# A change to a kernel

A Trainium2 kernel in raw Bass. Each change is traced through the code before it is run; then its result is given, and at the end why.

## The inputs

From the reference program:

~~~python
D_MODEL = 1024
BATCH = 1
SEQ = 1024
DEPTH = 1
DEC_BATCH = 1
DEC_SEQ = 64
PAST_LEN = 1024
CHUNK = 64
Q_BLOCK = 128
MIX_WIDTH = D_MODEL // 2
H_A = 4
DV_A = MIX_WIDTH // H_A
DK_A = DV_A // 2
QK_A = H_A * DK_A
GATE_RANK = 16
GATE_TAU = 16.0
H_B = 8
DH_B = MIX_WIDTH // H_B
N_BRANCH = 2
N_GROUPS = 4
EXPERTS_PER_GROUP = 8
N_EXPERTS = N_GROUPS * EXPERTS_PER_GROUP
TOP_K = 2
D_EXPERT = D_MODEL // 2
MOE_BLOCK = 128
RMS_EPS = 1e-6
SPLIT_POINTS = (QK_A, 2 * QK_A, 2 * QK_A + MIX_WIDTH, 2 * QK_A + 2 * MIX_WIDTH,
                2 * QK_A + 2 * MIX_WIDTH + GATE_RANK, 2 * QK_A + 3 * MIX_WIDTH + GATE_RANK,
                2 * QK_A + 4 * MIX_WIDTH + GATE_RANK, 2 * QK_A + 5 * MIX_WIDTH + GATE_RANK)
IN_WIDTH = 2 * QK_A + 5 * MIX_WIDTH + GATE_RANK + N_BRANCH * D_MODEL
kernel_name = 'gla_stickbreak_hmoe_stream_step'
_drawn_inputs = setup_inputs
def setup_inputs(seed: int = 0) -> dict:
    key = jax.random.key(seed)
    ks = jax.random.split(key, 24)
    f32 = jnp.float32
    def nrm(k, shape, scale):
        return jax.random.normal(k, shape, f32) * scale
    return {
        'x_prompt': nrm(ks[0], (BATCH, SEQ, D_MODEL), 1.0),
        'x_sample': nrm(ks[1], (DEC_BATCH, DEC_SEQ, D_MODEL), 1.0),
        'state_gla': nrm(ks[2], (DEPTH, DEC_BATCH, H_A, DK_A, DV_A), 0.5),
        'cache_sb_k': nrm(ks[3], (DEPTH, DEC_BATCH, PAST_LEN, H_B, DH_B), 1.0),
        'cache_sb_v': nrm(ks[4], (DEPTH, DEC_BATCH, PAST_LEN, H_B, DH_B), 1.0),
        'norm_mix_gain': 1.0 + nrm(ks[5], (DEPTH, D_MODEL), 0.02),
        'w_in': nrm(ks[6], (DEPTH, D_MODEL, IN_WIDTH), D_MODEL ** -0.5),
        'w_gla_gate_up': nrm(ks[7], (DEPTH, GATE_RANK, QK_A), GATE_RANK ** -0.5),
        'b_gla_gate': nrm(ks[8], (DEPTH, QK_A), 0.02),
        'gla_norm_gain': 1.0 + nrm(ks[9], (DEPTH, DV_A), 0.02),
        'w_branch': nrm(ks[10], (DEPTH, N_BRANCH, MIX_WIDTH, D_MODEL), MIX_WIDTH ** -0.5),
        'w_out': nrm(ks[11], (DEPTH, D_MODEL, D_MODEL), D_MODEL ** -0.5),
        'norm_ffn_gain': 1.0 + nrm(ks[12], (DEPTH, D_MODEL), 0.02),
        'w_router_group': nrm(ks[13], (DEPTH, D_MODEL, N_GROUPS), D_MODEL ** -0.5),
        'b_router_group': nrm(ks[14], (DEPTH, N_GROUPS), 0.01),
        'w_router_expert': nrm(ks[15], (DEPTH, D_MODEL, N_EXPERTS), D_MODEL ** -0.5),
        'b_router_expert': nrm(ks[16], (DEPTH, N_EXPERTS), 0.01),
        'w_exp_gate': nrm(ks[17], (DEPTH, N_EXPERTS, D_MODEL, D_EXPERT), D_MODEL ** -0.5),
        'w_exp_up': nrm(ks[18], (DEPTH, N_EXPERTS, D_MODEL, D_EXPERT), D_MODEL ** -0.5),
        'w_exp_down': nrm(ks[19], (DEPTH, N_EXPERTS, D_EXPERT, D_MODEL), D_EXPERT ** -0.5),
        'norm_final_gain': 1.0 + nrm(ks[20], (D_MODEL,), 0.02),
    }
def setup_inputs(seed=0):
    import zlib
    import numpy as np
    out = dict(_drawn_inputs(seed))
    spreads = {}
    factors = {'b_gla_gate': 6.45,
     'b_router_group': 4.42,
     'b_router_expert': 3.395,
     'norm_final_gain': 25.504,
     'gla_norm_gain': 3.158,
     'cache_sb_k': 2.791}
    for name, (base, spread) in spreads.items():
        noise = np.random.default_rng([zlib.crc32(name.encode()), seed]).standard_normal(out[name].shape)
        drawn = base * np.exp(spread * noise) if base else spread * noise
        out[name] = __import__('jax').numpy.asarray(drawn.astype(out[name].dtype))
    for name, factor in factors.items():
        out[name] = (out[name] * factor).astype(out[name].dtype)
    return out
~~~

## The kernel

This version passes the check below. Parts that the changes do not touch are left out, as marked.

~~~python
from contextlib import ExitStack
import numpy as np
import concourse.bass as bass
from concourse import mybir
P = 128
D = 1024
SEQ, DEC, PAST = 1024, 64, 1024
TILES = (SEQ + DEC + P - 1) // P
PROMPT_TILES = SEQ // P
ROWS = TILES * P
SAMPLE = TILES - 1
KD = D // P
MIX = D // 2
H_A, DV = 4, 128
DK = 64
# ... lines 16 to 20 left out
GROUPS, PER_GROUP, EXPERTS = 4, 8, 32
ROUTES = GROUPS + EXPERTS
FF = D // 2
EPS = 1e-6
N = 512
# ... lines 26 to 30 left out
ASSIGNED = 2 * (SEQ + DEC)
BLOCKS = EXPERTS + ASSIGNED // P
# ... lines 33 to 38 left out
I32 = mybir.dt.int32
# ... lines 40 to 53 left out
    def __init__(self, engine, sem, start=0):
        self.engine, self.sem, self.start, self.count = engine, sem, start, 0
# ... lines 56 to 68 left out
def constants_pool(pool, s, iota, tri, made, done):
# ... lines 70 to 84 left out
    for where, op, fill, base, step, mult in selects:
        pool.affine_select(out=where, in_=where, compare_op=op, fill=fill, base=base, pattern=[[step, P]],
                           channel_multiplier=mult).then_inc(done, 1)
    pool.iota(iota[:, 0:EXPERTS], pattern=[[1, EXPERTS]], base=0, channel_multiplier=0).then_inc(done, 1)
    pool.iota(iota[:, EXPERTS:], pattern=[[1, GROUPS]], base=0, channel_multiplier=0).then_inc(done, 1)
    pool.iota(s.assignment[:], pattern=[[P, TILES], [0, 2]], base=0, channel_multiplier=1).then_inc(done, 1)
def constants_vector(dve, s, iota, tri, done, cast):
    dve.wait_ge(done, 9)
# ... lines 93 to 97 left out
    dve.tensor_scalar(s.tri_mid[0:64, :], tri[0:64, :], -1 / GATE_TAU, None, ALU.add).then_inc(cast, 1)
    dve.tensor_copy(s.tri_mid[64:P, :], tri[64:P, :]).then_inc(cast, 1)
def mix_in(nc, s, io):
    SLICES, STAGES, BANKS = 12, 3, 2
# ... lines 102 to 219 left out
        at = ended["prep", m]
# ... lines 221 to 224 left out
        at = ended["z", u]
# ... lines 226 to 230 left out
        before = (pair - 1) * UNITS_PAIR
# ... lines 232 to 240 left out
        at = ended["gate", b]
# ... lines 242 to 247 left out
        before = ended["mix", t - 1] if t else ended["ends",] + 4.0
# ... lines 249 to 258 left out
    with ExitStack() as ctx:
        sb = lambda name, shape, dt=F32: ctx.enter_context(nc.sbuf_tensor(name, shape, dt))
# ... lines 261 to 311 left out
        p_bank = ctx.enter_context(nc.psum_tensor("p_bank", [P, BANKS, N], F32))
# ... lines 313 to 400 left out
        def _(sp):
# ... lines 402 to 425 left out
            for _, kind, *what in sp_steps:
# ... lines 427 to 437 left out
                else:
# ... lines 439 to 477 left out
                    elif kind == "state_out":
                        (t,) = what
                        j, out = (1, io["gla_sample"]) if t == SAMPLE else (0, io["gla_prompt"])
                        rows = out.rearrange("a b h k v -> (a b h) k v")
                        sp.wait_ge(stated, t + 1)
                        for g in range(G):
                            for v in range(2):
                                sp.dma_start(rows[2 * g + v], state[v * DK:(v + 1) * DK, j, g]).then_inc(state_out, 16)
# ... lines 486 to 496 left out
        def slice_high(act, n):
            act.wait_ge(w_loaded[n % SLICES], 16 * (n // SLICES + 1))
            cols = slice_columns(n)
            act.activation(w_hi[:, n % SLICES, cols], w_raw[:, n % SLICES, cols], ACT.Copy).then_inc(w_high, 1)
        def ht_high_part(act, t):
            act.wait_ge(x_turned, t + 1)
            n = DEC if t == SAMPLE else P
            act.activation(ht_hi[:, :, t * P:t * P + n], turned_x[t % 2][:, :, 0:n], ACT.Copy).then_inc(ht_high, 1)
        @block.scalar
        def _(act):
# ... lines 507 to 527 left out
            for _, kind, *what in act_steps:
# ... lines 529 to 545 left out
                elif kind == "prep_high":
# ... lines 547 to 549 left out
                    act.activation(qk_hi[:, first * P:(first + n) * P], t_bank[:, prep_turn[m] % 2, 0:n * P],
                                   ACT.Copy).then_inc(qk_high, 1)
# ... lines 552 to 574 left out
                elif kind == "turned":
# ... lines 576 to 582 left out
                    for v in range(2):
                        rows = slice(v * DK, (v + 1) * DK)
                        act.activation(turned_q[rows, t % 2, v], blocks[rows, 0:G], ACT.Copy).then_inc(turned_out, 1)
                    act.activation(turned_k[:, t % 2], blocks[:, G:2 * G], ACT.Copy).then_inc(turned_out, 1)
# ... lines 587 to 598 left out
                else:
                    pair, part = what
                    act.wait_ge(attended, 2 * (pair * UNITS_PAIR + (UNITS_PAIR - 1 if part else FULL)) + 2)
                    if part == 0:
                        if pair:
                            act.wait_ge(o_stored, 16 * pair)
                        act.activation(o_nat[:, 0:PROMPT_TILES].rearrange("p t (h d) -> p h t d", d=DH),
                                       o_bank[:].rearrange("p h (t d) -> p h t d", d=DH), ACT.Copy).then_inc(o_moved, 1)
                    else:
                        act.activation(o_nat[:, SAMPLE].rearrange("p (h d) -> p h d", d=DH), o_bank[:, :, 0:DH],
                                       ACT.Copy).then_inc(o_moved, 1)
        def evacuate(dve, g):
            dve.wait_ge(product, g + 1)
            pos, t = groups[g]
            if ORDER[pos] == RANKS:
                if t == 2:
# ... lines 615 to 618 left out
                    dve.tensor_tensor(out, p_bank[0:RANK, g % BANKS, 0:DEC], out, ALU.add).then_inc(evacuated, 1)
# ... lines 620 to 626 left out
            if t == SAMPLE:
# ... lines 628 to 630 left out
                dve.tensor_tensor(out, p_bank[0:DEC, g % BANKS], out, ALU.add).then_inc(evacuated, 1)
# ... lines 632 to 642 left out
        def _(dve):
# ... lines 644 to 672 left out
            for _, kind, *what in dve_steps:
# ... lines 674 to 695 left out
                elif kind == "bias":
# ... lines 697 to 700 left out
                    dve.tensor_tensor(gate[:, at:at + width], gate_bank(b)[:, 0:width],
                                      bias[:].rearrange("p a n -> p (a n)")[:, 0:width], ALU.add).then_inc(biased, 1)
# ... lines 703 to 757 left out
                elif kind == "reduce":
                    (t,) = what
                    dve.wait_ge(squared_o, t + 1)
                    dve.tensor_reduce(stat_o[:, 0, t], square_o[:].rearrange("p (h v) -> p h v", v=DV), X,
                                      ALU.add).then_inc(summed_sq, 1)
                elif kind == "rescale":
# ... lines 764 to 767 left out
                    dve.tensor_tensor(normed_o[:].rearrange("p (h v) -> p h v", v=DV),
                                      o_bank[:, t % 2].rearrange("p (h v) -> p h v", v=DV),
                                      stat_o[:, 2, t].unsqueeze(2).to_broadcast([P, H_A, DV]), ALU.mult).then_inc(scaled_o, 1)
# ... lines 771 to 779 left out
        def _(pool):
# ... lines 781 to 790 left out
            for _, kind, *what in pool_steps:
# ... lines 792 to 805 left out
                elif kind == "root":
                    (t,) = what
                    pool.wait_ge(summed_sq, t + 1)
                    pool.tensor_scalar(stat_o[:, 1, t], stat_o[:, 0, t], 1.0 / DV, EPS, ALU.mult, ALU.add).then_inc(rooted_o, 1)
# ... lines 810 to 834 left out
        def multiply(pe, g, k):
# ... lines 836 to 845 left out
            if ORDER[pos] == RANKS and t == 2:
                out, rows = p_bank[:, g % BANKS, 0:P], rows_of(SAMPLE)
                pe.matmul(out, w_hi[:, j, 0:P], ht_hi[:, k, rows], start=(k == 0), stop=False)
                last = pe.matmul(out, w_lo[:, j, 0:P], ht_hi[:, k, rows], start=False, stop=(k == KD - 1))
            elif t == SAMPLE:
                out, rows = p_bank[:, g % BANKS], rows_of(SAMPLE)
                pe.matmul(out, ht_hi[:, k, rows], w_hi[:, j], start=(k == 0), stop=False)
                last = pe.matmul(out, ht_hi[:, k, rows], w_lo[:, j], start=False, stop=(k == KD - 1))
            elif ORDER[pos] == RANKS:
                width = width_of(g)
                out, rows = p_bank[:, g % BANKS, 0:width], slice(t * N, t * N + width)
# ... lines 857 to 859 left out
            else:
                out, rows = p_bank[:, g % BANKS], rows_of(t)
# ... lines 862 to 869 left out
        def _(pe):
# ... lines 871 to 881 left out
            for kind, *what in pe_steps:
# ... lines 883 to 894 left out
                elif kind == "z":
# ... lines 896 to 911 left out
                    for h, rows in enumerate(heads):
                        last = pe.matmul(z_bank[:, h, 0:n * P], qk_lo[rows, q], qk_hi[rows, keys], start=False,
# ... lines 914 to 919 left out
                elif kind == "turn":
# ... lines 921 to 925 left out
                    for j in range(unit(u)[3]):
                        last = pe.transpose(t_bank[:, turn_no % 2, j * P:(j + 1) * P], beta[:, u % 2, h, j * P:(j + 1) * P],
                                            s.ident[:])
# ... lines 929 to 956 left out
                elif kind == "gla_turn":
# ... lines 958 to 963 left out
                    for j in range(4):
                        last = pe.transpose(t_bank[:, t % 2, j * P:(j + 1) * P], qkvr[:, t % 2, j * P:(j + 1) * P], s.ident[:])
# ... lines 966 to 1026 left out
def expert_piece(s, io, j, expert):
    return s.expert_raw[:, j], io["w_experts"][bass.ds(expert * (6 * P) + j * P, P), :]
def merge(nc, s, io, sb, sem, banks, link):
# ... lines 1030 to 1053 left out
    both = sb("both", [P, EXPERTS], BF16)
    place, picked = sb("place", [P, EXPERTS]), sb("picked", [P, 2, EXPERTS])
    slot_f = sb("slot_f", [P, 2, 2])
    slot = sb("slot", [P, TILES, 2], I32)
    late_slot, late_f = sb("late_slot", [P, TILES, 2], I32), sb("late_f", [P, TILES, 2])
    late_pick = m_b[:, 0:2 * TILES * EXPERTS].rearrange("p (c e) -> p c e", e=EXPERTS)
    empty = sb("empty", [P, 2 * (BLOCKS + 1)])
    entry = sb("entry", [P, TILES, 2, 2])
    odds, pair, total = sb("odds", [P, 2, GROUPS]), sb("pair", [P, 2]), sb("total", [P, 1])
    blocks_i, blocks_f = sb("blocks_i", [P, EXPERTS], I32), sb("blocks_f", [P, 4, EXPERTS])
    behind = m[0:1, 0:(BLOCKS + 1 - EXPERTS) * EXPERTS].rearrange("p (b e) -> p b e", e=EXPERTS)
    owner_f = sb("owner_f", [1, BLOCKS + 1])
    y = banks[:, 0:4].rearrange("p (w b) n -> p w (b n)", w=2)
    turn = banks[:, 4:6].rearrange("p b (k c) -> p (b k) c", c=P)
    out = banks[:, 6:8].rearrange("p b n -> p (b n)")
# ... lines 1069 to 1088 left out
    def load_tile(sp, t, kind, sample=False):
        if kind == "o":
            sp.dma_start(o_nat[:], io["mixed"][bass.ds(t * P, P), :]).then_inc(o_in, 16)
        elif kind == "gates":
            sp.dma_start(gates[:], io["projected"][bass.ds(t * P, P), COL_GATES:MAIN]).then_inc(gates_in, 16)
        else:
            src = io["x_rows"] if sample else io["x_prompt"]
            sp.dma_start(x_t[:], src[bass.ds(t * P, P), :]).then_inc(x_in, 16)
    def feed(sp, t, gates_next=True, o_after=True, output=True, x_next="prompt"):
# ... lines 1098 to 1103 left out
        if output:
            sp.wait_ge(x_done, t)
            sp.dma_start(io["x_mid"][bass.ds((t - 1) * P, P), :], x_new[:]).then_inc(x_stored, 16)
# ... lines 1107 to 1109 left out
            sp.dma_start(io["h_mid"][bass.ds((t - 1) * P, P), :], h_new[:]).then_inc(h_stored, 16)
# ... lines 1111 to 1124 left out
        feed(sp, 0, output=False)
# ... lines 1126 to 1131 left out
        feed(sp, SAMPLE, gates_next=False, o_after=False, x_next="sample")
        feed(sp, SAMPLE + 1, gates_next=False, o_after=False, x_next=None)
    def first_branch(pe, which):
        for k in range(which * KD // 2, (which + 1) * KD // 2):
            first, final = k % 4 == 0, k % 4 == 3
            pe.wait_ge(w_split, k + 1)
            for n in range(D // N):
                cols = slice(n * N, (n + 1) * N)
# ... lines 1140 to 1143 left out
    def branch(pe, which):
        for n in range(D // N):
            cols = slice(n * N, (n + 1) * N)
# ... lines 1147 to 1152 left out
    def turned(pe, source):
        for k in range(KD):
            last = pe.transpose(turn[:, k], source[:, k * P:(k + 1) * P], s.ident[:])
        return last
    def output_half(pe, n):
        cols = slice(n * N, (n + 1) * N)
# ... lines 1159 to 1241 left out
    def h_evac(act, t):
        act.wait_ge(h_turned_s, t + 1)
        act.activation(h_turned[:], turn[:], ACT.Copy).then_inc(h_out, 1)
    def chance(act, t):
        act.wait_ge(hot_done, t + 1)
        rel = s.group_rel[:, bass.ds(t, 1)].rearrange("p a g -> p (a g)")
        act.activation(odds[:, 0], rel, ACT.Sigmoid).then_inc(chances, 1)
        act.activation(odds[:, 1], rel, ACT.Sigmoid, scale=-1.0).then_inc(chances, 1)
        act.activation(pair[:, 0:1], s.gap[:, bass.ds(t, 1)], ACT.Sigmoid).then_inc(chances, 1)
        act.activation(pair[:, 1:2], s.gap[:, bass.ds(t, 1)], ACT.Sigmoid, scale=-1.0).then_inc(chances, 1)
    def step_act(act, t, branches=True, o_next=True, output=True, routes=True):
        if routes:
            h_evac(act, t - 2)
        if o_next:
            act.wait_ge(o_turned, t + 2)
            act.activation(o_hi[:], turn[:], ACT.Copy).then_inc(o_high, 1)
            act.wait_ge(gates_in, t * 16 + 32)
            act.activation(gates[:], gates[:], ACT.Sigmoid).then_inc(opened, 1)
        if branches:
            act.wait_ge(m_turned, t + 1)
            act.activation(m_hi[:], turn[:], ACT.Copy).then_inc(m_high, 1)
# ... lines 1263 to 1268 left out
    def scalar(act):
# ... lines 1270 to 1272 left out
        for j in range(PIECES):
            if j == 1:
                act.wait_ge(o_turned, 1)
                act.activation(o_hi[:], turn[:], ACT.Copy).then_inc(o_high, 1)
            if j == KD:
# ... lines 1278 to 1280 left out
                act.activation(o_hi[:], turn[:], ACT.Copy).then_inc(o_high, 1)
            if j == KD + KD // 2:
                act.wait_ge(m_turned, 1)
                act.activation(m_hi[:], turn[:], ACT.Copy).then_inc(m_high, 1)
            act.wait_ge(w_loaded[j], 16)
            act.activation(w_hi[j // KD][:, j % KD], w_raw[j // KD][:, j % KD],
                           ACT.Copy).then_inc(w_high, 1)
# ... lines 1288 to 1304 left out
    def first_peak(dve, chain, values, width, top, number, iota):
        chain.link(dve.tensor_reduce(top, values, X, ALU.max))
        chain.link(dve.tensor_scalar(cand[:, 0:width], values, top, 64.0, ALU.is_lt, ALU.mult))
        chain.link(dve.tensor_tensor(cand[:, 0:width], cand[:, 0:width], iota, ALU.add))
        chain.link(dve.tensor_reduce(number, cand[:, 0:width], X, ALU.min))
    def choose(dve, t, base):
# ... lines 1311 to 1313 left out
        chain.mark(dve.tensor_scalar(s.group_rel[:, bass.ds(t, 1)].rearrange("p a g -> p (a g)"), logits[:, EXPERTS:],
                                     peak[:, 0:1], None, ALU.subtract))
        chain.link(dve.tensor_scalar(group_hot[:], iota_g, peak[:, 1:2], None, ALU.is_equal))
        chain.link(dve.tensor_scalar(group_hot[:], group_hot[:], -1.0, -MASKED, ALU.add, ALU.mult))
        chain.link(dve.tensor_tensor(open_l[:].rearrange("p (g e) -> p g e", e=PER_GROUP),
                                     logits[:, 0:EXPERTS].rearrange("p (g e) -> p g e", e=PER_GROUP),
                                     group_hot[:].unsqueeze(2).to_broadcast([P, GROUPS, PER_GROUP]), ALU.add))
        for j in range(2):
            number = s.number[:, bass.ds(t * 2 + j, 1)]
            first_peak(dve, chain, open_l[:], EXPERTS, peak[:, 2 + j:3 + j], number, iota_e)
            hot = hot_rows[:, bass.ds(t * 2 + j, 1)].rearrange("p a e -> p (a e)")
            chain.link(dve.tensor_scalar(hot, iota_e, number, None, ALU.is_equal))
            if j == 0:
                chain.link(dve.scalar_tensor_tensor(open_l[:], hot, 3 * MASKED, open_l[:], ALU.mult, ALU.add))
        chain.mark(dve.tensor_tensor(s.gap[:, bass.ds(t, 1)], peak[:, 2:3], peak[:, 3:4], ALU.subtract))
        hots = hot_rows[:, bass.ds(t * 2, 2)]
        chain.link(dve.tensor_scalar(hots, hots, s.valid[:, bass.ds(t, 1)], None, ALU.mult))
        dve.tensor_tensor(both[:], hot_rows[:, bass.ds(t * 2, 1)].rearrange("p a e -> p (a e)"),
                          hot_rows[:, bass.ds(t * 2 + 1, 1)].rearrange("p a e -> p (a e)"), ALU.add).then_inc(hot_done, 1)
        return chain.count
    def assign(dve, t, base, counts=y[:, 1, 0:2 * EXPERTS]):
        chain = Chain(dve, place_chain, base)
        dve.wait_ge(counted, t + 1)
        chain.link(dve.tensor_tensor(place[:], counts[:, 0:EXPERTS], s.carry[:], ALU.add))
        dve.tensor_tensor(s.carry[:], s.carry[:], counts[:, EXPERTS:], ALU.add).then_inc(counts_read, 1)
        chain.link(dve.tensor_tensor(picked[:], hot_rows[:, bass.ds(t * 2, 2)],
                                     place[:].unsqueeze(1).to_broadcast([P, 2, EXPERTS]), ALU.mult))
        at = s.at[:, bass.ds(t * 2, 2)]
        chain.link(dve.tensor_reduce(at, picked[:], X, ALU.add))
        chain.mark(dve.tensor_scalar(slot_f[:, 0], at, float(P), float(NOWHERE), ALU.is_ge, ALU.mult))
        chain.link(dve.scalar_tensor_tensor(slot_f[:, 1], s.number[:, bass.ds(t * 2, 2)], float(P), at, ALU.mult,
                                            ALU.add))
        dve.scalar_tensor_tensor(slot[:, bass.ds(t, 1)].rearrange("p a k -> p (a k)"), slot_f[:, 0],
                                 s.nowhere[:, bass.ds(t, 1)], slot_f[:, 1], ALU.add, ALU.add).then_inc(slots_ready, 1)
        return chain.count
    ROUTE_LINKS, PLACE_LINKS = 21, 5
    def read_logits(dve, t, out=route_out):
        dve.wait_ge(routed, t + 1)
        dve.tensor_tensor(logits[:], out, b_route[:], ALU.add).then_inc(logits_read, 1)
    def mix(dve, t):
# ... lines 1354 to 1359 left out
        dve.tensor_tensor(m[:], m[:], m_b[:], ALU.add).then_inc(m_done, 1)
    def step_dve(dve, t, branches=True, o_next=True, output=True, routes=True):
# ... lines 1362 to 1370 left out
        if output:
# ... lines 1372 to 1374 left out
            dve.tensor_tensor(x_new[:], out[:], x_t[:], ALU.add).then_inc(x_done, 1)
# ... lines 1376 to 1378 left out
        if output:
            dve.wait_ge(squared, t)
            dve.tensor_scalar(stat[:, 1:2], stat[:, 0:1], 1.0 / D, EPS, ALU.mult, ALU.add).then_inc(meaned, 1)
# ... lines 1382 to 1388 left out
    def share(dve, t):
# ... lines 1390 to 1393 left out
        chain.link(dve.tensor_reduce(total[:], odds[:, 0], X, ALU.add))
        chain.link(dve.reciprocal(total[:], total[:]))
        dve.tensor_scalar(entry[:, bass.ds(t, 1), :, 1].rearrange("p a k -> p (a k)"), pair[:], total[:, 0:1], None,
                          ALU.mult).then_inc(share_set, 1)
        assert chain.count == SHARE_LINKS
    def late(dve):
# ... lines 1400 to 1403 left out
        chain.link(dve.tensor_scalar(blocks_i[:], s.carry[:], float(P - 1), None, ALU.add))
        chain.link(dve.tensor_scalar(blocks_i[:], blocks_i[:], 7, None, ALU.arith_shift_right))
        chain.link(dve.tensor_scalar(extra, blocks_i[:], -1.0, 0.0, ALU.add, ALU.max))
        chain.link(dve.memset(zero, 0.0))
        chain.link(dve.tensor_tensor_scan(upto, extra, zero, zero[:, 0:1], ALU.add, ALU.add))
        chain.link(dve.tensor_tensor(start, upto, extra, ALU.subtract))
        chain.link(dve.tensor_scalar(start, start, float(EXPERTS - 1), float(P), ALU.add, ALU.mult))
        chain.link(dve.tensor_tensor(late_pick, hot_rows[:], start.unsqueeze(1).to_broadcast([P, 2 * TILES, EXPERTS]),
                                     ALU.mult))
        pick = late_f[:].rearrange("p t k -> p (t k)")
        chain.link(dve.tensor_reduce(pick, late_pick, X, ALU.add))
        chain.link(dve.tensor_tensor(pick, pick, s.at[:], ALU.add))
        early = late_pick[:, 0, 0:2 * TILES]
        chain.link(dve.tensor_scalar(early, s.at[:], float(P), float(NOWHERE), ALU.is_lt, ALU.mult))
        chain.link(dve.tensor_tensor(late_slot[:].rearrange("p t k -> p (t k)"), pick, early, ALU.add))
        more = BLOCKS + 1 - EXPERTS
        chain.link(dve.tensor_tensor(behind, upto[0:1, :].unsqueeze(1).to_broadcast([1, more, EXPERTS]),
                                     s.iota[0:1, 0:more].unsqueeze(2).to_broadcast([1, more, EXPERTS]), ALU.is_le))
        chain.link(dve.tensor_reduce(owner_f[:, EXPERTS:], behind, X, ALU.add))
        chain.link(dve.tensor_scalar(owner_f[:, EXPERTS:], owner_f[:, EXPERTS:], float(EXPERTS - 1), None, ALU.min))
        chain.link(dve.tensor_copy(owner_f[:, 0:EXPERTS], s.iota[0:1, 0:EXPERTS]))
        chain.link(dve.tensor_copy(s.owner[:, 0:BLOCKS + 1], owner_f[:]))
        pairs = s.owner[:, BLOCKS + 1:BLOCKS + 2]
        chain.link(dve.tensor_scalar(pairs, upto[0:1, EXPERTS - 1:EXPERTS], 1.0, None, ALU.add))
        dve.tensor_scalar(pairs, pairs, 1, None, ALU.arith_shift_right).then_inc(late_ready, 1)
    def scatter(pool, slots, t, done):
        rows = DEC if t == SAMPLE else P
        for j in range(2):
            pool.indirect_dma_start(io["slot_table"], bass.IndirectOffsetOnAxis(ap=slots[0:rows, t, j:j + 1], axis=0),
                                    entry[0:rows, t, j], None, bounds_check=SLOTS - 1,
                                    oob_is_err=False).then_inc(done, 16)
    def vector(dve):
# ... lines 1436 to 1460 left out
        dve.tensor_tensor(x_new[:], out[:], x_t[:], ALU.add).then_inc(x_done, 1)
        dve.wait_ge(squared, TILES)
        dve.tensor_scalar(stat[:, 1:2], stat[:, 0:1], 1.0 / D, EPS, ALU.mult, ALU.add).then_inc(meaned, 1)
# ... lines 1464 to 1495 left out
    def late_scatter(pool):
        pool.wait_ge(late_ready, 1)
        more = pool.value_load(s.owner[0:1, BLOCKS + 1:BLOCKS + 2])
# ... lines 1499 to 1508 left out
def experts(nc, s, io, sb, sem, banks, link):
# ... lines 1510 to 1512 left out
    LATER = BLOCKS + 1 - EXPERTS
# ... lines 1514 to 1517 left out
    x_nat = s.place(nc, "x_nat", [P, D], F32, 24 * N)[:]
    y_out = s.place(nc, "y_out", [P, D], F32, 24 * N + D)[:]
    x_second = s.place(nc, "x_second", [P, D], F32, 24 * N + 2 * D)[:]
    opened = s.place(nc, "opened", [P, FF], F32, 24 * N + 3 * D)
    hidden = s.place(nc, "hidden", [P, FF], F32, 24 * N + 3 * D + FF)
    x_hi = s.place(nc, "x_hi", [P, KD, P], F32R, 4 * KD * D + 8 * D)
    x_lo = s.place(nc, "x_lo", [P, KD, P], F32R, 4 * KD * D + 9 * D)
    a_hi = s.place(nc, "a_hi", [P, FK, P], F32R, 4 * KD * D + 10 * D)
# ... lines 1526 to 1538 stand in the diff
        sem("later_in"), sem("later_turned"), sem("later_frame"), sem("later_share"))
    rows_zeroed = sem("rows_zeroed")
    loaded = (s.first_loaded, [sem(f"we_loaded_odd{j}") for j in range(6)])
    high = [sem(f"we_high{j}") for j in range(6)]
    split = [sem(f"we_split{j}") for j in range(6)]
    first_gathered, gathered, x_turned, x_high, x_low = sem("first_gathered"), sem("gathered"), sem("x_turned"), sem("x_high"), sem("x_low")
# ... lines 1545 to 1547 left out
    y_moved, y_scattered = sem("y_moved"), sem("y_scattered")
    gather_set, scatter_set = sem("gather_set"), sem("scatter_set")
    gather_begun, scatter_begun, rows_begun, slots_begun = sem("gather_begun"), sem("scatter_begun"), sem("rows_begun"), sem("slots_begun")
    def count_of(engine):
        engine.wait_ge(link.late_ready, 1)
        pairs = engine.value_load(s.owner[0:1, BLOCKS + 1:BLOCKS + 2], min_val=0, max_val=(BLOCKS + 1 - EXPERTS) // 2)
# ... lines 1554 to 1565 left out
    def owner_of(sp, b):
        return sp.value_load(s.owner[0:1, bass.ds(b, 1)], min_val=0, max_val=EXPERTS - 1)
    def sync(sp):
# ... lines 1569 to 1573 left out
        sp.dma_start(table[:], io["slot_table"][0:EXPERTS * P, :].rearrange("(b p) a -> b p a", p=P)).then_inc(table_in, 16)
        load_gates(sp, 2, 0, 2)
        load_gates(sp, 3, 1, 3)
        load_downs(sp, 2, 0, 2)
        end = count_of(sp)
        with sp.Fori(4, end, 2) as i:
            for b, odd in ((i, 0), (i + 1, 1)):
                load_gates(sp, b, odd, owner_of(sp, b))
                load_downs(sp, b - 1, 1 - odd, owner_of(sp, b - 1))
# ... lines 1583 to 1596 stand in the diff
        last.then_inc(x_turned, 1)
    def gate_up(pe, i, odd, rows_next=x_nat):
        pe.wait_ge(x_low, i + 1)
        pe.wait_ge(a_done, i)
        for j in (G0, U0, G1, U1):
            pe.wait_ge(split[j], i + 2)
            for kk in range(HALF):
                k = (j // 2) * HALF + kk
                cols = slice(kk * FF, (kk + 1) * FF)
# ... lines 1606 to 1612 left out
    def down(pe, i, odd, last_block=False):
# ... lines 1614 to 1616 left out
        for half, j in enumerate((G0, U0) if last_block else (D0, D1)):
            pe.wait_ge(split[j], i + (3 if last_block else 2))
            for kk in range(2):
                k = half * 2 + kk
                for n in range(2):
                    cols = slice(kk * D + n * N, kk * D + (n + 1) * N)
                    out = y[:, n * N:(n + 1) * N]
                    pe.matmul(out, a_hi[:, k], w_hi[:, j, cols], start=(k == 0), stop=False)
                    pe.matmul(out, a_hi[:, k], w_lo[odd][:, D0 + half, cols], start=False, stop=False)
                    last = pe.matmul(out, a_lo[:, k], w_hi[:, j, cols], start=False, stop=(k == FK - 1))
            last.then_inc(d_used, 1)
    def turn_hidden(pe, i):
        pe.wait_ge(a_done, i + 1)
        pe.wait_ge(a_low, i)
        for k in range(FK):
            last = pe.transpose(turn_a[:, k], hidden[:, k * P:(k + 1) * P], s.ident[:])
        last.then_inc(a_turned, 1)
    def tensor(pe):
        pe.sem_inc(gu_used, 4)
        pe.sem_inc(d_used, 2)
# ... lines 1637 to 1642 stand in the diff
        keep_awake(pe, s, link.unread, 14)
        gate_up(pe, 0, 0, x_second)
        turn_hidden(pe, 0)
# ... lines 1646 to 1651 stand in the diff
        end = count_of(pe)
        with pe.Fori(2, end - 2, 2) as i:
            for b, odd in ((i, 0), (i + 1, 1)):
                gate_up(pe, b, odd)
                down(pe, b - 1, 1 - odd)
                turn_hidden(pe, b)
# ... lines 1658 to 1661 left out
        link.spread_rows(pe, banks[:, 7, 0:P])
        down(pe, end - 2, 0)
        turn_hidden(pe, end - 1)
        link.shared_rows(pe, y_out, turn_x)
        down(pe, end - 1, 1, last_block=True)
    def high_part(act, j, b, odd):
# ... lines 1668 to 1672 left out
        act.activation(w_hi[:, j], w_raw[odd][:, j], ACT.Copy).then_inc(high[j], 1)
    def last_high(act, j, slot, end):
        act.wait_ge(loaded[1][j], end * 8)
        act.wait_ge(gu_used, end * 4 + (slot + 1))
        act.activation(w_hi[:, slot], w_raw[1][:, j], ACT.Copy).then_inc(high[slot], 1)
    def first_high(act, j):
        act.wait_ge(s.first_loaded[j], 16)
        act.activation(w_hi[:, j], w_raw[0][:, j], ACT.Copy).then_inc(high[j], 1)
    def zero_rows(pool):
        pool.memset(x_nat, 0.0).then_inc(rows_zeroed, 1)
        pool.memset(x_second, 0.0).then_inc(rows_zeroed, 1)
        pool.wait_ge(rows_zeroed, 2)
    link.first_high, link.zero_rows = first_high, zero_rows
    link.x_second, link.x_nat, link.y_out = x_second, x_nat, y_out
    def rows_high(act, i):
        act.wait_ge(x_turned, i + 1)
        act.wait_ge(gu_used, i * 4 + 4)
        act.activation(x_hi[:], turn_x[:], ACT.Copy).then_inc(x_high, 1)
    def open_gate(act, i):
        act.wait_ge(gu_used, i * 4 + 8)
        act.wait_ge(a_done, i)
        act.activation(opened[:], gu[:, 0], ACT.Silu).then_inc(gate_open, 1)
    def hidden_high(act, i):
        act.wait_ge(a_turned, i + 1)
        act.wait_ge(d_used, i * 2 + 2)
        act.activation(a_hi[:], turn_a[:], ACT.Copy).then_inc(a_high, 1)
# ... lines 1699 to 1705 stand in the diff
            hidden_high(act, i - 1)
            if y_before:
                move_y(act, i - 2, first_y)
            if first_down:
                first_high(act, D1)
            else:
# ... lines 1712 to 1718 left out
            rows_high(act, i + 1)
            high_part(act, U1, i + 1, 1 - odd)
        if not before:
            first_high(act, D0)
        else:
# ... lines 1724 to 1741 stand in the diff
            for b, odd in ((i, 1), (i + 1, 0)):
                block_act(act, b, odd)
        hidden_high(act, end - 2)
        move_y(act, end - 3)
        high_part(act, D1, end - 2, 0)
# ... lines 1747 to 1751 left out
        move_y(act, end - 2, done=link.prev_moved)
# ... lines 1753 to 1774 left out
    def block_dve(dve, i, odd, before=True, more=True):
# ... lines 1776 to 1786 left out
    def vector(dve):
# ... lines 1788 to 1793 left out
        block_dve(dve, 0, 0, before=False)
        end = count_of(dve)
# ... lines 1796 to 1802 left out
        link.slot_lists(dve, frame[:, bass.ds(end - 2, 2)], share[:, bass.ds(end - 2, 2)])
        hide(dve, end - 1)
        low_part(dve, D1, end, 1, U0)
        link.match_slots(dve, banks[:, 7, 0:P])
# ... lines 1807 to 1814 left out
        dve.wait_ge(d_used, end * 2 + 2)
        link.add_last(dve, y)
        link.norm_rows(dve, 6)
        link.norm_slots(dve, 1)
        for o in range(7, TILES):
            link.norm_rows(dve, o)
# ... lines 1821 to 1851 stand in the diff
        set_scatter(pool, 0, first=True)
        set_gather(pool, 2)
        gather(pool, 2)
        set_gather(pool, 3)
        gather(pool, 3)
        pool.wait_ge(later_frame, 1)
        set_gather(pool, 4)
        end = count_of(pool)
        with pool.Fori(2, end - 3) as i:
            scatter_y(pool, i - 2)
            gather(pool, i + 2)
            set_scatter(pool, i - 1)
            set_gather(pool, i + 3)
        scatter_y(pool, end - 5)
        gather(pool, end - 1)
        set_scatter(pool, end - 4)
# ... lines 1868 to 1874 stand in the diff
    ORDER = (SAMPLE, *range(SAMPLE))
    rows = [link.x_second] + [s.place(nc, f"x_final{o}", [P, D], F32, (o - 1) * D)[:] for o in range(1, TILES)]
    x_slots, out_slots = [link.m_b[:], link.x_nat], [link.h_new[:], link.y_out]
    square, gain = link.m, link.gain
    stat = sb("stat_final", [P, 3, TILES + 2])
    at, at_prompt, at_sample = sb("slot_at", [P, 2], I32), sb("slot_at_prompt", [P, 2], I32), sb("slot_at_sample", [P, 2], I32)
    weight, number, only, shifted = (sb("slot_weight", [P, 2]), sb("slot_number", [P, 2]), sb("slot_only", [P, 2]),
                                     sb("slot_shifted", [P, 2]))
# ... lines 1883 to 1887 left out
    listed, list_chain, spread_turned = sem("slots_listed"), sem("slot_list_chain"), sem("spread_turned")
# ... lines 1889 to 1899 left out
    def load_rows(sp, orders):
        for o in orders:
            t, h = ORDER[o], height(o)
            sp.dma_start(rows[o][0:h], io["x_mid"][t * P:t * P + h, :]).then_inc(x_in[o], 16)
    def sync(sp):
        for o, t in enumerate(ORDER):
            sp.wait_ge(normed, o + 1)
            if t == SAMPLE:
                sp.dma_start(io["y_sample"][0], rows[o][0:DEC]).then_inc(sample_rows, 16)
            else:
                sp.dma_start(io["y_prompt"][0, t * P:(t + 1) * P, :], rows[o]).then_inc(prompt_rows, 16)
# ... lines 1911 to 1913 left out
    def square_of(act, order, x, column, h=P):
# ... lines 1915 to 1917 left out
        act.activation(stat[0:h, 1, column:column + 1], stat[0:h, 0, column:column + 1], ACT.Copy, bias=EPS).then_inc(meaned, 1)
    def square_rows(act, o):
        act.wait_ge(x_in[o], 16)
        square_of(act, SQUARES[o], rows[o][0:height(o)], o, height(o))
    def square_slots(act, w):
        act.wait_ge((prev_added, last_added)[w], 1)
        square_of(act, SQUARES[f"slots{w}"], x_slots[w], TILES + w)
    lists = Link()
    def slot_lists(dve, frames, shares):
        chain = lists.chain = Chain(dve, list_chain)
        dve.tensor_copy(weight[:], shares).then_inc(listed, 1)
        dve.tensor_copy(at[:], frames).then_inc(listed, 1)
        chain.link(dve.tensor_copy(number[:], frames))
        dve.tensor_copy(spread[:], number[:, 1:2].to_broadcast([P, P])).then_inc(listed, 1)
    def match_slots(dve, spread_t):
# ... lines 1933 to 1938 left out
        chain.link(dve.scalar_tensor_tensor(only[:, 0:1], twice[:], float(NOWHERE), number[:, 0:1], ALU.mult, ALU.add))
        dve.tensor_copy(at_prompt[:], only[:]).then_inc(placed, 1)
        chain.link(dve.tensor_scalar(shifted[:], only[:], float(SEQ), float(NOWHERE), ALU.is_lt, ALU.mult))
        chain.link(dve.tensor_tensor(shifted[:], shifted[:], only[:], ALU.add))
        dve.tensor_scalar(at_sample[:], shifted[:], float(SEQ), None, ALU.subtract).then_inc(placed, 1)
    def spread_rows(pe, spread_t):
        pe.wait_ge(listed, 3)
        pe.transpose(spread_t, spread[:], s.ident[:]).then_inc(spread_turned, 1)
# ... lines 1947 to 1953 left out
    def add_prev(dve):
        dve.wait_ge(slots_in[0], 16)
        dve.wait_ge(prev_moved, 1)
        dve.tensor_tensor(x_slots[0], x_slots[0], link.y_out, ALU.add).then_inc(prev_added, 1)
    def add_shared(dve, shared):
        dve.wait_ge(slots_in[1], 16)
        dve.wait_ge(shared_done, 1)
        dve.tensor_tensor(x_slots[1], x_slots[1], shared.rearrange("p k c -> p (k c)"), ALU.add).then_inc(shared_added, 1)
    def add_last(dve, y):
        dve.wait_ge(shared_added, 1)
        dve.scalar_tensor_tensor(x_slots[1], y[:], weight[:, 1:2], x_slots[1], ALU.mult, ALU.add).then_inc(last_added, 1)
    def norm_rows(dve, o):
        if o == 0:
            dve.wait_ge(gain_in, 16)
        h = slice(0, height(o))
        dve.wait_ge(rooted, SQUARES[o] + 1)
        dve.scalar_tensor_tensor(rows[o][h], rows[o][h], stat[h, 2, o:o + 1], gain[h], ALU.mult, ALU.mult).then_inc(normed, 1)
    def norm_slots(dve, w):
        column = TILES + w
        dve.wait_ge(rooted, SQUARES[f"slots{w}"] + 1)
# ... lines 1974 to 1983 left out
    def gpsimd(pool, last_frame, last_prompt, last_sample):
        def gather_slots(w):
            pool.indirect_dma_start(x_slots[w], None, io["x_mid"], bass.IndirectOffsetOnAxis(ap=at[:, w:w + 1], axis=0),
                                    bounds_check=last_frame, oob_is_err=False).then_inc(slots_in[w], 16)
        def store_slots(w, out, where, last):
            pool.indirect_dma_start(out, bass.IndirectOffsetOnAxis(ap=where[:, w:w + 1], axis=0), out_slots[w], None,
                                    bounds_check=last, oob_is_err=False).then_inc(slots_stored, 16)
        pool.wait_ge(listed, 3)
# ... lines 1992 to 2016 left out
def feed_forward(nc, s, io):
    with ExitStack() as ctx:
        sb = lambda name, shape, dt=F32: ctx.enter_context(nc.sbuf_tensor(name, shape, dt))
# ... lines 2020 to 2023 left out
        banks = ctx.enter_context(nc.psum_tensor("banks_ffn", [P, 8, N], F32))
        link = Link()
        merge_sync, merge_tensor, merge_scalar, merge_vector, merge_gpsimd = merge(nc, s, io, sb, sem, banks, link)
        expert_sync, expert_tensor, expert_scalar, expert_vector, expert_gpsimd = experts(nc, s, io, sb, sem, banks, link)
# ... lines 2028 to 2053 left out
SCRATCH = {"projected": ((ROWS, MAIN), F32), "x_rows": ((ROWS, D), F32), "mixed": ((ROWS, D), F32),
           "x_mid": ((ROWS, D), F32), "h_mid": ((ROWS, D), F32), "slot_table": ((SLOTS, 2), F32)}
class Shared:
    def __init__(self, nc, ctx):
        sb = lambda name, shape, dt=F32: ctx.enter_context(nc.sbuf_tensor(name, shape, dt))
        self.ident, self.ident_b = sb("ident", [P, P]), sb("ident_b", [P, P], BF16)
# ... lines 2060 to 2064 left out
        self.assignment, self.rank_t = sb("assignment", [P, TILES, 2], I32), sb("rank_t", [RANK, ROWS])
        self.group_rel, self.gap = sb("group_rel", [P, TILES, GROUPS]), sb("gap", [P, TILES])
        self.number, self.at, self.carry = sb("number", [P, 2 * TILES]), sb("at", [P, 2 * TILES]), sb("carry", [P, EXPERTS])
        self.first_loaded = [ctx.enter_context(nc.semaphore(f"we_first_loaded{j}")) for j in range(6)]
        self.owner = sb("owner", [1, BLOCKS + 2], I32)
# ... lines 2070 to 2073 left out
    io = {**ins, **outs, **scratch}
# ... lines 2075 to 2084 left out
def laid_out(inputs):
# ... lines 2086 to 2088 left out
    w_main = np.concatenate([w_in[:, :lr], w_in[:, lr + RANK:]], axis=1)
    w_main = np.ascontiguousarray(w_main.reshape(D, CHUNKS, N).transpose(1, 0, 2)).reshape(CHUNKS * D, N)
    pieces = np.empty((EXPERTS, 6, P, 4 * N), np.float32)
    halves = pieces[:, 0:4].reshape(EXPERTS, 2, 2, P, 4, FF)
    for which, name in enumerate(("w_exp_gate", "w_exp_up")):
        halves[:, :, which] = a[name].reshape(EXPERTS, 2, 4, P, FF).transpose(0, 1, 3, 2, 4)
    pieces[:, 4:6] = a["w_exp_down"].reshape(EXPERTS, 2, 2, P, D).transpose(0, 1, 3, 2, 4).reshape(EXPERTS, 2, P, 2 * D)
    pieces = pieces.reshape(EXPERTS * 6 * P, 4 * N)
    return {
# ... lines 2098 to 2103 left out
        "w_router": np.concatenate([a["w_router_expert"][0], a["w_router_group"][0]], axis=1),
# ... lines 2105 to 2120 left out
~~~

## The check

Each version is built for the chip and then run in the instruction-level simulator with its race detector on. The run must end, and the outputs must be finite and agree with the reference within bounds. A version can fail by a data race, a semaphore race, a deadlock, NaN or inf, wrong values, a read of memory that it has not written, or a refusal by the build. The simulator fills memory that was never written with NaN and refuses most reads of bytes that still belong to an earlier tile. The race detector takes semaphore waits and drains, with what follows from them, as order. Queue order serves between TensorE's matmuls and transposes, except in the row-tile case below; on another engine it does not order a compute instruction's write after an earlier compute instruction's read, whatever the distance. It also counts as data races, when nothing orders them, two engines on one PSUM bank and 32-partition quadrant, reads included; two matmuls from different row tiles of one tiling mode into one bank and quadrant; and two Pool instructions in which different Q7 cores both read or both write the same 16 partitions, the cores being counted from each operand's start partition. A wait on an engine's compute instruction covers its earlier compute instructions. Most reads of SBUF or PSUM bytes last written under another tensor's name are refused, padding included.

## Change 1, to the kernel above

~~~diff
--- before.py
+++ after.py
@@ -1526,13 +1526,16 @@
     a_lo = s.place(nc, "a_lo", [P, FK, P], F32R, 4 * KD * D + 10 * D + FF)
     table, later = sb("table", [EXPERTS, P, 2]), sb("later", [LATER, P, 2])
     frame, share = sb("frame", [P, BLOCKS + 1], I32), sb("share", [P, BLOCKS + 1])
-    gather_at, scatter_at = sb("gather_at", [P, 1], I32), sb("scatter_at", [P, 1], I32)
+    half_frame = sb("half_frame", [P // 2, 2, BLOCKS + 1], I32)
+    gather_at, scatter_at = sb("gather_at", [P // 2, 2], I32), sb("scatter_at", [P // 2, 2], I32)
     gu = banks[:, 0:2]
     y = banks[:, 2:4].rearrange("p b n -> p (b n)")
     turn_x = banks[:, 4:6].rearrange("p b (k c) -> p (b k) c", c=P)
     turn_a = banks[:, 6].rearrange("p (k c) -> p k c", c=P)
     listed = banks[:, 7, 0:2 * EXPERTS].rearrange("p (a e) -> p a e", a=2)
     listed_later = banks[:, 7, 2 * EXPERTS:2 * EXPERTS + 2 * LATER].rearrange("p (a e) -> p a e", a=2)
+    halves = banks[0:P // 2, 7, P:P + 2 * EXPERTS].rearrange("p (a e) -> p a e", a=2)
+    halves_later = banks[0:P // 2, 7, 2 * P:2 * P + 2 * LATER].rearrange("p (a e) -> p a e", a=2)
     table_in, table_turned, frame_ready, share_ready = (
         sem("table_in"), sem("table_turned"), sem("frame_ready"), sem("share_ready"))
     later_in, later_turned, later_frame, later_share = (
@@ -1583,14 +1586,14 @@
         load_downs(sp, end - 1, 1, owner_of(sp, end - 1))
         sp.wait_ge(gu_used, end * 4)
         sp.sem_inc(rows_begun, 1)
-        sp.wait_ge(y_scattered, end * 16 - 32)
+        sp.wait_ge(y_scattered, end * 32 - 64)
         sp.sem_inc(rows_begun, 1)
         link.load_rows(sp, range(TILES))
     def turn_rows(pe, i, rows=x_nat, first=False):
         if first:
-            pe.wait_ge(first_gathered, 16)
+            pe.wait_ge(first_gathered, 32)
         else:
-            pe.wait_ge(gathered, i * 16)
+            pe.wait_ge(gathered, i * 32)
             pe.wait_ge(x_low, i)
         for k in range(KD):
             last = pe.transpose(turn_x[:, k], rows[:, k * P:(k + 1) * P], s.ident[:])
@@ -1637,6 +1640,9 @@
         pe.wait_ge(link.x_done, TILES)
         pe.wait_ge(table_in, 16)
         for a in range(2):
+            slots = slice(a * (P // 2), (a + 1) * (P // 2))
+            pe.transpose(halves[:, a], table[:, slots, 0], s.ident[0:EXPERTS, 0:EXPERTS]).then_inc(table_turned, 1)
+        for a in range(2):
             pe.transpose(listed[:, a], table[:, :, a], s.ident[0:EXPERTS, 0:EXPERTS]).then_inc(table_turned, 1)
         keep_awake(pe, s, link.unread, 30)
         turn_rows(pe, 0, first=True)
@@ -1646,6 +1652,8 @@
         gate_up(pe, 1, 1)
         pe.wait_ge(later_in, 16)
         for a in range(2):
+            slots = slice(a * (P // 2), (a + 1) * (P // 2))
+            pe.transpose(halves_later[:, a], later[:, slots, 0], s.ident[0:LATER, 0:LATER]).then_inc(later_turned, 1)
             pe.transpose(listed_later[:, a], later[:, :, a], s.ident[0:LATER, 0:LATER]).then_inc(later_turned, 1)
         down(pe, 0, 0)
         turn_hidden(pe, 1)
@@ -1699,7 +1707,7 @@
     def move_y(act, i, first=False, done=None):
         act.wait_ge(d_used, i * 2 + 4)
         if not first:
-            act.wait_ge(y_scattered, i * 16)
+            act.wait_ge(y_scattered, i * 32)
         act.activation(y_out, y[:], ACT.Copy, scale=share[:, bass.ds(i, 1)]).then_inc(done or y_moved, 1)
     def block_act(act, i, odd, before=True, y_before=True, first_y=False, more=True, first_down=False):
         if before:
@@ -1724,18 +1732,20 @@
             high_part(act, D0, i, odd)
     def scalar(act):
         act.sem_inc(y_moved, 1)
-        act.wait_ge(table_turned, 2)
-        act.activation(frame[:, 0:EXPERTS], listed[:, 0], ACT.Copy).then_inc(frame_ready, 1)
+        act.wait_ge(table_turned, 4)
+        act.activation(half_frame[:, :, 0:EXPERTS], halves, ACT.Copy).then_inc(frame_ready, 1)
+        act.activation(frame[:, 0:EXPERTS], listed[:, 0], ACT.Copy).then_inc(share_ready, 1)
         act.activation(share[:, 0:EXPERTS], listed[:, 1], ACT.Copy).then_inc(share_ready, 1)
         act.wait_ge(link.x_stored, 16 + 16 * TILES)
         rows_high(act, 0)
         block_act(act, 0, 0, before=False, y_before=False)
         block_act(act, 1, 1, y_before=False, first_down=True)
-        act.wait_ge(later_turned, 2)
-        act.activation(frame[:, EXPERTS:], listed_later[:, 0], ACT.Copy).then_inc(later_frame, 1)
+        act.wait_ge(later_turned, 4)
+        act.activation(half_frame[:, :, EXPERTS:], halves_later, ACT.Copy).then_inc(later_frame, 1)
+        act.activation(frame[:, EXPERTS:], listed_later[:, 0], ACT.Copy).then_inc(later_share, 1)
         act.activation(share[:, EXPERTS:], listed_later[:, 1], ACT.Copy).then_inc(later_share, 1)
-        act.wait_ge(share_ready, 1)
-        act.wait_ge(later_share, 1)
+        act.wait_ge(share_ready, 2)
+        act.wait_ge(later_share, 2)
         block_act(act, 2, 0, first_y=True)
         end = count_of(act)
         with act.Fori(3, end - 1, 2) as i:
@@ -1821,31 +1831,36 @@
     def gpsimd(pool):
         last_frame = pool.to_reg(SEQ + DEC - 1)
         def gather_rows(pool, at, rows, done=gathered):
-            pool.indirect_dma_start(rows, None, io["h_mid"], bass.IndirectOffsetOnAxis(ap=at, axis=0),
-                                    bounds_check=last_frame, oob_is_err=False).then_inc(done, 16)
+            for a in range(2):
+                half = slice(a * (P // 2), (a + 1) * (P // 2))
+                pool.indirect_dma_start(rows[half], None, io["h_mid"], bass.IndirectOffsetOnAxis(ap=at[:, a], axis=0),
+                                        bounds_check=last_frame, oob_is_err=False).then_inc(done, 16)
         def set_gather(pool, i):
-            pool.wait_ge(gathered, i * 16 - 16)
-            pool.tensor_copy(gather_at[:], frame[:, bass.ds(i, 1)]).then_inc(gather_set, 1)
+            pool.wait_ge(gathered, i * 32 - 32)
+            pool.tensor_copy(gather_at[:].unsqueeze(2), half_frame[:, :, bass.ds(i, 1)]).then_inc(gather_set, 1)
         def gather(pool, i):
             pool.wait_ge(gather_set, i - 1)
             pool.wait_ge(x_turned, i)
             pool.sem_inc(gather_begun, 1)
-            gather_rows(pool, gather_at[:], x_nat)
+            gather_rows(pool, gather_at[:].unsqueeze(2), x_nat)
         def set_scatter(pool, i, first=False):
             if not first:
-                pool.wait_ge(y_scattered, i * 16)
-            pool.tensor_copy(scatter_at[:], frame[:, bass.ds(i, 1)]).then_inc(scatter_set, 1)
+                pool.wait_ge(y_scattered, i * 32)
+            pool.tensor_copy(scatter_at[:].unsqueeze(2), half_frame[:, :, bass.ds(i, 1)]).then_inc(scatter_set, 1)
         def scatter_y(pool, i):
             pool.wait_ge(scatter_set, i + 1)
             pool.wait_ge(y_moved, i + 2)
             pool.sem_inc(scatter_begun, 1)
-            pool.indirect_dma_start(io["x_mid"], bass.IndirectOffsetOnAxis(ap=scatter_at[:], axis=0), y_out, None,
-                                    bounds_check=last_frame, oob_is_err=False, compute_op=ALU.add).then_inc(y_scattered, 16)
+            for a in range(2):
+                half = slice(a * (P // 2), (a + 1) * (P // 2))
+                pool.indirect_dma_start(io["x_mid"], bass.IndirectOffsetOnAxis(ap=scatter_at[:, a:a + 1], axis=0),
+                                        y_out[half], None, bounds_check=last_frame, oob_is_err=False,
+                                        compute_op=ALU.add).then_inc(y_scattered, 16)
         pool.wait_ge(frame_ready, 1)
         pool.wait_ge(link.h_stored, 16 + 16 * TILES)
         pool.wait_ge(link.x_stored, 16 + 16 * TILES)
-        gather_rows(pool, frame[:, 0:1], x_nat, first_gathered)
-        gather_rows(pool, frame[:, 1:2], x_second)
+        gather_rows(pool, half_frame[:, :, 0:1], x_nat, first_gathered)
+        gather_rows(pool, half_frame[:, :, 1:2], x_second)
         link.late_scatter(pool)
         pool.dma_start(later[:], io["slot_table"][EXPERTS * P:SLOTS, :].rearrange("(b p) a -> b p a", p=P)).then_inc(
             later_in, 16)
@@ -1868,7 +1883,7 @@
         scatter_y(pool, end - 4)
         set_scatter(pool, end - 3)
         scatter_y(pool, end - 3)
-        pool.wait_ge(y_scattered, end * 16 - 32)
+        pool.wait_ge(y_scattered, end * 32 - 64)
         pool.sem_inc(slots_begun, 1)
     return sync, tensor, scalar, vector, gpsimd
 def final(nc, s, io, sb, sem, link):
~~~

### Trace

1. The diff in order.
 - Buffers: `half_frame` [64, 2, BLOCKS+1] I32 is new. `gather_at` and `scatter_at` go from [128, 1] to [64, 2].
 - PSUM: `halves` takes bank 7, partitions 0-63, columns 128-191. `halves_later` takes columns 256 onward.
 - SP: the `y_scattered` wait becomes `end * 32 - 64`.
 - `turn_rows`: the waits become 32 and `i * 32`.
 - PE: two more transposes on `table_turned` and two more on `later_turned`.
 - ACT: `move_y` waits `i * 32`. There are two more copies, and the `frame` copies now increment `share_ready` and `later_share`.
 - Pool: each gather and scatter becomes two 64-row DMAs, with matching waits.

2. Sizes. ASSIGNED = 2 * 1088 = 2176, so BLOCKS = 32 + 17 = 49 and LATER = 18. Bank 7 holds `listed` in columns 0-63, `listed_later` in 64-99, `halves` in 128-191 and `halves_later` in 256-291. All are below 512 and disjoint. SBUF grows by 400 bytes for `half_frame` and 8 for the two index tiles. The growth is small and the total cannot be formed from the printed lines.

3. Are the new transposes legal and right? `table[:, slots, 0]` is 32 partitions by 64 elements at step 2. With a 32x32 identity the output is [64, 32], the shape of `halves[:, a]`. The later pair is [18, 64] with an 18x18 identity, giving [64, 18]. All operands start at partition 0, so there is one row tile. Element (p, a, e) is the frame of slot 64a + p of block e. The ACT copies keep shapes [64, 2, 32] and [64, 2, 18], and write 50-wide rows at columns 0-31 and 32-49. Each later read column has a writer under the name `half_frame`.

4. Can the bits or banks clash? Nothing accumulates in bank 7 among these outputs. The Trainium skill's PSUM page says a first matmul clears bits, not data, so the four transposes leave each other's values intact. Before them PE waits `link.x_done` at TILES, which covers DVE's last read of merge's `out` in banks 6-7. ACT waits `table_turned` at 4, and the fourth increment comes after both `halves` and both `listed` transposes.

5. May PE write `halves_later` while ACT still reads `halves`? PE first runs `gate_up(pe, 1, 1)`, which waits `x_low` at 2. The low part of block 1 needs the rows turned and rounded, and `rows_high` for block 1 stands in ACT's program behind the three table copies. The DVE line that joins `x_high` to `x_low` is left out. There is a second path: `turn_rows` of block 1 needs `gathered` at 32, from a gather Pool issues after `frame_ready`. That covers only the first ACT copy. For the rest, `gate_up` also waits `split` at 3 for block 1, whose weight parts pass through ACT's `high_part(act, U1, ...)`, issued after the copies. The old `listed_later` write needed that same order, and the new writes add no earlier access.

6. The later side: the four transposes each increment `later_turned`, and ACT waits 4. `later_share` is then raised twice and `share_ready` has been raised twice, so the waits at 2 cover `frame` and `share` both. `later_frame` follows the new `half_frame` copy, and Pool waits it at 1 before `set_gather(pool, 4)`. DVE reads `frame` only in `slot_lists` after its block loop, behind ACT work issued much later than both copies.

7. Does Pool's early read race ACT's later write of `half_frame`? `set_scatter(0)`, `set_gather(2)` and `set_gather(3)` read words 0/50, 2/52 and 3/53 of each partition. ACT writes words 32-49 and 82-99. The bytes are disjoint, although the spans interleave. Only a detector that rounds a strided operand to its bounding span would object, and the check speaks of the same memory. This stays a small risk.

8. Gather shapes. `half_frame[:, :, 0:1]` indexed `[:, a]` is [64, 1], and `gather_at[:].unsqueeze(2)` gives the same. The destination `rows[half]` is 64 partitions by 1024. Half 1 writes partitions 64-127 with indices from partitions 0-63. The offsets form a list of 64 for 64 rows, so count and order agree. The Pool copies use start partition 0 on both sides, so core k serves the same 16 partitions throughout.

9. Gather counts. Block 0 uses `first_gathered` = 32, and PE waits 32. Block 1 brings `gathered` to 32, and PE waits 1 * 32. `set_gather(2)` waits 32, then gather 2 brings 64. `set_gather(3)` waits 64 before overwriting `gather_at`, and gather 3 brings 96. In a middle trip i = 10, `gather(12)` brings 384 and `set_gather(13)` waits 13 * 32 - 32 = 384. The last, `gather(end - 1)`, brings (end - 1) * 32, which PE's turn of that block waits for. Only one pair is in flight, so the DMA page's warning about shared semaphores does not bite: each threshold is the full sum of everything issued.

10. Scatter counts. `scatter_y(0)` brings 32. `set_scatter(1)` waits 32 and `move_y(1)` waits 32 before `y_out` is overwritten. For i = 10, `scatter_y(8)` brings 288 and `set_scatter(9)` waits 288. The tail ends with `scatter_y(end - 3)`, which makes end - 2 scatters and 32 * end - 64, exactly the SP and Pool waits. No printed wait keeps a multiple of 16 on these two semaphores.

11. The two halves of one scatter both add into `io["x_mid"]` with no wait between them. The DMA page warns that accumulates on the same bytes lose updates. Do they share a row? A block belongs to one expert. In `choose`, the first pick is masked by `3 * MASKED`, so a token's two experts differ and each token stands once in an expert's slots. Unused slots carry the out-of-range frame and are dropped by `bounds_check`. The rows are therefore disjoint within a block, and between blocks `set_scatter` waits for both halves. Kept `scatter` likewise writes distinct rows of one table with two unordered DMAs, which shows that row-level addresses are told apart there, though without an add.

12. Is every row of `x_nat` defined? Halves 0-63 and 64-127 cover it, and skipped rows keep the zeroes of `zero_rows` or older finite rows. `y_out` is read by both halves and is written only after `y_scattered` covers both.

13. Weighing: counts, shapes and slot order close everywhere. The riskiest access is the pair of unordered accumulating scatters into `x_mid`. It is closed by the uniqueness of a token within one expert and by `pool.wait_ge(y_scattered, i * 32)` between blocks. Smaller doubts are the interleaved spans of `half_frame` and the few hundred added bytes. The forecast is a pass.

Verdict before the run: it passes the check (chance of passing: 82 in 100).

### Result

The version passed the check. It also gave the right result on a Trainium2 chip.

## Why change 1 passed

A near version failed with a data race:

~~~text
PsumBankConflict: PSUM bank conflict (core 0): Activation READ(banks_ffn) and the earlier PE WRITE(banks_ffn) both use PSUM bank 7, partitions 0-31, and nothing orders them: the earlier instruction is PE instruction #5072 and engine Activation is only synchronized with PE instructions through #5070.
Prior Instruction I-9248 :  PE Matmult out=[dt.float32@banks_ffn_set+3616:[[4096, 128], [1, 32]]] in=[dt.float32@ident_set:[[128, 32], [1, 32]], dt.float32@table_set+1:[[256, 32], [2, 128]]] start_tensor_calc=True stop_tensor_calc=True is_transpose=True tile_size=(32, 128) tile_position=(0, 0)  update:S[table_turned]++1
[cut]
~~~

From that version to this one:

~~~diff
--- before.py
+++ after.py
@@ -1733,7 +1733,6 @@
     def scalar(act):
         act.sem_inc(y_moved, 1)
-        act.wait_ge(table_turned, 2)
+        act.wait_ge(table_turned, 4)
         act.activation(half_frame[:, :, 0:EXPERTS], halves, ACT.Copy).then_inc(frame_ready, 1)
-        act.wait_ge(table_turned, 4)
         act.activation(frame[:, 0:EXPERTS], listed[:, 0], ACT.Copy).then_inc(share_ready, 1)
         act.activation(share[:, 0:EXPERTS], listed[:, 1], ACT.Copy).then_inc(share_ready, 1)
~~~

The closest place to a break is ACT's first copy out of bank 7. PE issues four transposes into that bank, two into `halves` and then two into `listed`, each incrementing `table_turned`. `halves` is complete at count 2, but the `listed` transposes still write the same bank. The check counts two engines on one bank and quadrant as a race even where the columns differ, here 128 to 191 against 0 to 63.

`act.wait_ge(table_turned, 4)` now stands ahead of `act.activation(half_frame[:, :, 0:EXPERTS], halves, ACT.Copy)`, so all four writes precede every ACT read. The near version waited for 2 there and for 4 only after that copy. Its message fits: Activation was synchronized only through PE #5070, while #5072 also writes bank 7, partitions 0-31, and nothing orders the two. Its input offset `table_set+1` makes #5072 the a = 1 `listed` transpose. The message does not print the reader; likely it is the `halves` copy.

The later group has the same form: `act.wait_ge(later_turned, 4)` precedes its first copy. The rule comes from the message and the Trainium skill's PSUM page, which guards by bank and quadrant, not by address. That page describes a real chip error for such overlaps; the near version on the chip is not run.

The trace in hindsight. The forecast was right. Step 4 decided it: `ACT waits table_turned at 4, and the fourth increment comes after both halves and both listed transposes`. It gave the closing fact without saying that the first copy needs only two of those increments for its data and the other two for the bank. Step 13 ranked the two scatters into `x_mid` as riskiest instead. Step 5 rests partly on the left-out DVE line, step 6 on left-out DVE code for the claim about `frame`, and step 2 could form no space total. The pass settles, for the simulator, the interleaved spans of `half_frame`, the space, and the paired scatters; the chip run adds only a right result.

To carry over. When new PE writes join a PSUM bank that another engine reads, check that the first reader waits for every earlier-issued write to that bank and quadrant, not only for the writes that produce its own columns.
